# A change to a kernel

A Trainium2 kernel in raw Bass. Each change is traced through the code before it is run; then its result is given, and at the end why.

## The inputs

From the reference program:

~~~python
D_MODEL = 1024
BATCH = 1
SEQ = 512
DEPTH = 1
DEC_BATCH = 1
DEC_SEQ = 1024
PAST_LEN = 128
GRID_W = 64
N_Q_HEADS = 16
N_KV_HEADS = 4
HEAD_DIM = 64
Q_BLOCK = 128
ROPE_THETA = 10000.0
AXIS_DIM = HEAD_DIM // 2
Q_WIDTH = N_Q_HEADS * HEAD_DIM
KV_WIDTH = N_KV_HEADS * HEAD_DIM
SSM_WIDTH = 512
SSM_GROUP = 16
N_SSM_GROUPS = SSM_WIDTH // SSM_GROUP
SSM_STATE = 64
N_DIRECTIONS = 2
STEP_MIN = 1e-3
STEP_MAX = 1e-1
D_FF = 4 * D_MODEL
EPS = 1e-6
IN_WIDTH = Q_WIDTH + 2 * KV_WIDTH + SSM_WIDTH + 2 * D_MODEL
SPLIT_POINTS = (
    Q_WIDTH,
    Q_WIDTH + KV_WIDTH,
    Q_WIDTH + 2 * KV_WIDTH,
    Q_WIDTH + 2 * KV_WIDTH + SSM_WIDTH,
    Q_WIDTH + 2 * KV_WIDTH + SSM_WIDTH + D_MODEL,
)
kernel_name = "hybrid_gated_s5_axial_gqa_encoder"
_drawn_inputs = setup_inputs
def setup_inputs(seed: int = 0) -> dict:
    key = jax.random.key(seed)
    ks = jax.random.split(key, 24)
    f32 = jnp.float32
    def normal(k, shape, scale):
        return jax.random.normal(k, shape, f32) * scale
    n_idx = jnp.arange(SSM_STATE, dtype=f32)
    lam_shape = (DEPTH, N_DIRECTIONS, N_SSM_GROUPS, SSM_STATE)
    return {
        "x_prompt": jax.random.normal(ks[0], (BATCH, SEQ, D_MODEL), f32),
        "x_sample": jax.random.normal(ks[1], (DEC_BATCH, DEC_SEQ, D_MODEL), f32),
        "norm_mix": 1.0 + normal(ks[2], (DEPTH, D_MODEL), 0.02),
        "w_in": normal(ks[3], (DEPTH, D_MODEL, IN_WIDTH), D_MODEL ** -0.5),
        "q_norm": 1.0 + normal(ks[4], (DEPTH, HEAD_DIM), 0.02),
        "k_norm": 1.0 + normal(ks[5], (DEPTH, HEAD_DIM), 0.02),
        "w_attn_proj": normal(ks[6], (DEPTH, Q_WIDTH, D_MODEL), Q_WIDTH ** -0.5),
        "ssm_lambda_re": -0.5 + normal(ks[7], lam_shape, 0.01),
        "ssm_lambda_im": math.pi * n_idx + normal(ks[8], lam_shape, 0.01),
        "ssm_log_step": jax.random.uniform(ks[9], (DEPTH, N_DIRECTIONS, N_SSM_GROUPS), f32,
                                           math.log(STEP_MIN), math.log(STEP_MAX)),
        "ssm_b_re": normal(ks[10], (DEPTH, N_DIRECTIONS, N_SSM_GROUPS, SSM_STATE, SSM_GROUP), SSM_GROUP ** -0.5),
        "ssm_b_im": normal(ks[11], (DEPTH, N_DIRECTIONS, N_SSM_GROUPS, SSM_STATE, SSM_GROUP), SSM_GROUP ** -0.5),
        "ssm_c_re": normal(ks[12], (DEPTH, N_DIRECTIONS, N_SSM_GROUPS, SSM_GROUP, SSM_STATE), SSM_STATE ** -0.5),
        "ssm_c_im": normal(ks[13], (DEPTH, N_DIRECTIONS, N_SSM_GROUPS, SSM_GROUP, SSM_STATE), SSM_STATE ** -0.5),
        "ssm_d": normal(ks[14], (DEPTH, SSM_WIDTH), 1.0),
        "w_glu_a": normal(ks[15], (DEPTH, SSM_WIDTH, D_MODEL), SSM_WIDTH ** -0.5),
        "w_glu_b": normal(ks[16], (DEPTH, SSM_WIDTH, D_MODEL), SSM_WIDTH ** -0.5),
        "w_out": normal(ks[17], (DEPTH, D_MODEL, D_MODEL), D_MODEL ** -0.5),
        "norm_mlp": 1.0 + normal(ks[18], (DEPTH, D_MODEL), 0.02),
        "w_ff1": normal(ks[19], (DEPTH, D_MODEL, D_FF), D_MODEL ** -0.5),
        "w_ff2": normal(ks[20], (DEPTH, D_FF, D_MODEL), D_FF ** -0.5),
    }
def setup_inputs(seed=0):
    import zlib
    import numpy as np
    out = dict(_drawn_inputs(seed))
    spreads = {}
    factors = {'norm_mix': 8.0, 'q_norm': 8.0, 'k_norm': 8.0, 'ssm_lambda_re': 8.0, 'norm_mlp': 3.251}
    for name, (base, spread) in spreads.items():
        noise = np.random.default_rng([zlib.crc32(name.encode()), seed]).standard_normal(out[name].shape)
        drawn = base * np.exp(spread * noise) if base else spread * noise
        out[name] = __import__('jax').numpy.asarray(drawn.astype(out[name].dtype))
    for name, factor in factors.items():
        out[name] = (out[name] * factor).astype(out[name].dtype)
    return out
~~~

## The kernel

This version passes the check below. Parts that the changes do not touch are left out, as marked.

~~~python
import math
from dataclasses import dataclass
from contextlib import ExitStack
import numpy as np
import concourse.bass as bass
from concourse import mybir
ALU = mybir.AluOpType
ACT = mybir.ActivationFunctionType
AX = mybir.AxisListType
F32 = mybir.dt.float32
F32R = mybir.dt.float32r
F16 = mybir.dt.float16
BF16 = mybir.dt.bfloat16
P = 128
D_MODEL = 1024
D_FF = 4096
HEAD = 64
NQ, NKV = 16, 4
LEN_A, LEN_B = 512, 1024
TOK = LEN_A + LEN_B
BLK = 512
# ... lines 22 to 27 left out
GROUPS, GC, STATE = 32, 16, 64
# ... lines 29 to 35 left out
def three_products(pe, out, whi, wlo, xhi, xlo, start, stop):
    pe.matmul(out, whi, xhi, start=start, stop=False)
    pe.matmul(out, whi, xlo, start=False, stop=False)
    return pe.matmul(out, wlo, xhi, start=False, stop=stop)
SWAP = [i ^ 1 for i in range(32)]
QK_T = V_T
CH_A, CH_B = LEN_A // CHUNK, LEN_B // CHUNK
NCH = CH_A + CH_B
BATCH = 4
TWO_PI = 2 * math.pi
C1 = 6.28125
C2 = float((np.float32(TWO_PI - C1).view(np.uint32) & np.uint32(0xfffff000)).view(np.float32))
C3 = TWO_PI - C1 - C2
ROUND = 1.5 * 2.0 ** 23
# ... lines 50 to 55 stand in the diff
class Stores:
    def __init__(self, nc, ctx):
        sem = lambda name: ctx.enter_context(nc.semaphore(name))
        self.u_v = [sem(f"stored_u_v{s}") for s in range(2)]
        self.gates = [sem(f"stored_gates{c}") for c in range(NBLK)]
        self.y = sem("stored_y")
        self.turn = sem("turn")
        self.attention = [sem(f"stored_attention{s}") for s in range(2)]
        self.stage = [ctx.enter_context(nc.sbuf_tensor(f"stage{s}", [P, TOK], F32)) for s in range(2)]
@dataclass
class Counted:
    sem: object
    base: int
    def wait(self, eng, n):
        eng.wait_ge(self.sem, self.base + n)
class Twice:
# ... lines 72 to 76 left out
    def again(self):
        x = [[Counted(s, 16 if b < 2 else 32) for s in self.x_in[b]] for b in range(NBLK)]
        rest = [Counted(s, n) for s, n in ((self.gain_in, 16), (self.ones_in, 64), (self.rope_in, 16),
                                           (self.par_in, 64), (self.cc_in, 16), (self.b_in, 16))]
        return x, rest
class Middle:
    def __init__(self, nc, ctx, st):
# ... lines 84 to 94 left out
        first, second = f32(block[0])[:, half:half + 2 * LEN_A], f32(block[2])
        self.v_raw = [[t_of[:, t * n:(t + 1) * n] for t in range(2)] for t_of, n in ((first, LEN_A), (second, LEN_B))]
        self.nmax = [st.stage[1][:, 16 * s:16 * s + BLK // P // 2].bitcast(F16) for s in range(NKV)]
        self.inverse = st.stage[1][:, 64:64 + 2 * (BLK // P)].rearrange("p (s j) -> p s j", s=2)
# ... lines 99 to 114 left out
    def load_first_keys(self, sp, roped, landed, tok, h0, h1):
        for rows in (0, HEAD):
            sp.dma_start(self.k1[rows:rows + HEAD, h0:h1, tok],
                         roped[0, NQ + h0:NQ + h1, :, tok].rearrange("h d n -> d h n")
                         ).then_inc(landed, 16)
    def load_low_keys(self, sp, roped, n, tok, h0, h1):
        sp.dma_start(self.k2[0:HEAD, h0:h1, tok],
# ... lines 122 to 125 left out
    def turn_v(self, pe, bank, i):
        c, t = divmod(i, 2)
        raw = self.v_raw[0 if c == 0 else 1][t]
        for j in range(4):
            kt = j if c == 0 else 4 * (c - 1) + j
            mm = pe.transpose(bank[:, j * P:(j + 1) * P], raw[:, kt * P:(kt + 1) * P], self.ident[:])
        mm.then_inc(self.v_turned, 1)
    def load_q(self, sp, roped, kv, head, blk):
        tok = bass.ds(blk * BLK, BLK)
        hi, lo = roped[0][head][:, tok], roped[1][head][:, tok]
        sp.dma_start(self.q1[kv][0:HEAD], hi).then_inc(self.q_in[kv], 16)
        sp.dma_start(self.q1[kv][HEAD:P], lo).then_inc(self.q_in[kv], 16)
        sp.dma_start(self.q2[kv][0:HEAD], hi).then_inc(self.q_in[kv], 16)
    def place_max(self, eng, u, s):
        eng.wait_ge(self.max_found, 4 * u + (2 + BLK // P))
        eng.dma_start(self.q2[s][HEAD:HEAD + 1].rearrange("o (p j) -> o p j", p=P),
# ... lines 142 to 144 left out
class Ahead:
    N_MIX = 6
    def __init__(self, nc, ctx, mid):
        sb = lambda name, shape, dt=F32: ctx.enter_context(nc.sbuf_tensor(name, shape, dt))
        sem = lambda name: ctx.enter_context(nc.semaphore(name))
        with nc.sbuf_tensor("a_v", [P, TOK // P, NKV, V_ROW + HEAD], F16) as self.v:
            pass
        with nc.sbuf_tensor("t_merge", [P, 6, BLK], F32) as self.merge:
# ... lines 153 to 155 left out
        self.over = sb("t_over", [P, 288])
# ... lines 157 to 164 left out
        self.gn = self.over[:, 280:280 + KD]
        self.eps = mid.eps
        self.quotient = sb("a_quotient", [P, 4, BLK])
        self.by_query = [self.quotient[:, s].rearrange("p (j c) -> p j c", c=P) for s in range(2)]
        self.inverse = mid.inverse
        self.pv_done = sem("a_pv_done")
        self.summed_up = sem("a_summed_up")
        self.turned = sem("a_turned")
        self.moved = sem("a_moved")
        self.normed = sem("a_normed")
# ... lines 175 to 196 left out
    def low(self, dve, c, k):
        _, hi, lo = self.chunk(c)
        dve.wait_ge(self.mixhi_ready, c + 1)
        half = dve.tensor_tensor(lo[:, k], f32(lo[:, k]), f32(hi[:, k]), ALU.subtract)
# ... lines 201 to 221 left out
        G, at = GROUPS, 0
# ... lines 223 to 256 left out
def project(nc, block, st, sh, twice, x_t, w_in, gain, ones_d, qk_gain, head_mean_d, tables_d, lam_d, step_d, b_d, c_d, d_d,
            sign_d, ident_d, proj, roped):
    with ExitStack() as ctx:
        sb = lambda name, shape, dt=F32: ctx.enter_context(nc.sbuf_tensor(name, shape, dt))
        sem = lambda name: ctx.enter_context(nc.semaphore(name))
        x_hi, x_lo, rs, w_raw, w_hi, w_lo, stage = sh.x_hi, sh.x_lo, sh.rs, sh.w_raw, sh.w_hi, sh.w_lo, st.stage
# ... lines 263 to 277 left out
        late = [stage[i % 2][:, i // 2 * BLK:(i // 2 + 1) * BLK] for i in (0, 2, 1, 3, 4, 5)]
# ... lines 279 to 370 left out
        def has(i, r, behind, own):
            return own if r >= 0 else behind
        @block.sync
        def _(sp):
# ... lines 375 to 407 left out
            def place(i, k):
                t = k + 6 if k < 0 else k
                head = 4 * i + (2 * (t // NBLK) - (4 if k < 0 else 0))
                return bass.ds(head * HEAD, P), cols(t % NBLK)
            rows_of = lambda l: roped[l].rearrange("h d n -> (h d) n")
            def pair(i, behind, own):
                for r in range(6):
# ... lines 415 to 419 left out
                    if has(i, k, behind, own):
# ... lines 421 to 424 left out
                    if has(i, k, behind, own):
                        rows, tok = place(i, k)
                        sp.wait_ge(hi_ready, 6 * i + (k + 1))
                        sp.dma_start(rows_of(0)[rows, tok], r_hi[:, k % 2]).then_inc(hi_out[k % 2], 16)
                        sp.wait_ge(lo_ready, 6 * i + (k + 1))
                        sp.dma_start(rows_of(1)[rows, tok], r_lo[:, k % 2]).then_inc(lo_out[k % 2], 16)
                if behind and not own:
                    sp.dma_start(bb_in, b_d).then_inc(b_in, 16)
                for s in range(1 if is_last(i) else 2) if not own else ():
# ... lines 434 to 436 left out
                    sp.dma_start(proj[2 * i + s], stage[s][:]).then_inc(stored[s], 16)
# ... lines 438 to 445 left out
        def _(act):
# ... lines 447 to 491 left out
            def pair(i, behind, own):
# ... lines 493 to 496 left out
                if behind and not own:
# ... lines 498 to 503 left out
                for r in range(6):
                    k = r - SUM_LAG
                    if has(i, k, behind, own):
# ... lines 507 to 510 left out
                    if has(i, r, behind, own):
# ... lines 512 to 514 left out
                        act.activation(sw[:, r % 2], stage[r // 3][:, cols(r % 3)],
# ... lines 516 to 522 left out
                    if has(i, k, behind, own):
# ... lines 524 to 531 left out
                if behind and not own:
                    for s in range(2):
                        act.wait_ge(angle_ready, 2 + s)
                        act.activation(stage[s][:], stage[s][:], ACT.Copy,
# ... lines 536 to 541 left out
        def _(pool):
# ... lines 543 to 549 left out
            def cmul(out, a, b, t):
# ... lines 551 to 555 left out
                tt(out[1], t[2], t[3], ALU.add)
# ... lines 557 to 576 left out
            tt(fac[:, 0], T4[1], T4[2], ALU.add)
# ... lines 578 to 585 left out
            tt(wf[:, 0], T4[0], T4[1], ALU.add)
# ... lines 587 to 596 left out
            tt(turn[:, 0, 1], unit[:, 3, 1], sign[:, 0:1].broadcast_to([P, G]), ALU.mult)
# ... lines 598 to 602 left out
            for j in range(4):
                n = 1 << j
                t_re, t_im = (turn[:, j, x].unsqueeze(2).broadcast_to([P, G, n]) for x in range(2))
# ... lines 606 to 613 left out
                tt(im[:, :, n:2 * n], im[:, :, n:2 * n], c, ALU.add)
            factors_made.append(n_link[0])
        @block.vector
        def _(dve):
# ... lines 618 to 631 left out
            def add_square(b, k):
# ... lines 633 to 635 left out
                dve.tensor_tensor(sq_sum[:, b % 2], sq_sum[:, b % 2], squares[k - 1],
                                  ALU.add).then_inc(sq_added, 1)
# ... lines 638 to 650 left out
            def gain_sizes():
                dve.wait_ge(x_mean, 1)
                link(dve.tensor_reduce(gain_turned[:, 0:1], mean[0:2, 0, 0:P], AX.X, ALU.max, apply_absolute_value=True))
                dve.tensor_tensor(gain_turned[:, 2:4], sh.ident[0:2, 0:2], gain_turned[:, 0:1].broadcast_to([2, 2]),
                                  ALU.mult).then_inc(eps_set, 1)
            def scale_gains():
                dve.wait_ge(x_mean, 2)
                size = power_of_two(gain_size, 0, mean[:, 1, 0:2])
                inverse = gain_size[:, 6:8]
                link(dve.reciprocal(inverse, size))
                link(dve.scalar_tensor_tensor(head_gain[:], inverse, ROPED_TOP / D_MODEL, head_gain[:], ALU.mult, ALU.mult))
                dve.scalar_tensor_tensor(sh.score_scale, size[:, 0:1], HEAD ** -0.5 * (D_MODEL / ROPED_TOP) ** 2,
# ... lines 663 to 687 left out
            def cosine(i, k, kind):
# ... lines 689 to 693 left out
                u = stage[k % 6 // 3][:, tok]
# ... lines 695 to 698 left out
            def sine_sum(i, k):
# ... lines 700 to 704 left out
                dve.tensor_tensor(qn[:, s], stage[k % 6 // 3][:, tok], sw[:, s], ALU.add).then_inc(sum_ready, 1)
# ... lines 706 to 709 left out
            def v_sizes(i, s):
                dve.wait_ge(evicted, 6 * i + (6 + 3 * s + 3))
                t = v_size[:, s]
                link(dve.tensor_reduce(t[:, 0:1], stage[s][:], AX.X, ALU.max, apply_absolute_value=True))
# ... lines 714 to 718 left out
                dve.reciprocal(sh.v_scale[:, s:s + 1], sh.v_unscale[:, s:s + 1]).then_inc(angle_ready, 1)
            def pair(i, behind, own, kinds=(0, 0), rows=range(6)):
                first = is_first(i)
                for r in rows:
                    s, b = divmod(r, NBLK)
                    dve.wait_ge(summed, 6 * i + (r + 1))
                    if b == 0 and not own and not (isinstance(i, int) and i == QK_PAIRS):
# ... lines 726 to 728 left out
                    dve.tensor_tensor(stage[s][:, cols(b)], acc[:, r], rs[:, cols(b)],
                                      ALU.mult).then_inc(evicted, 1)
                    if behind and not own and b == NBLK - 1:
# ... lines 732 to 735 left out
                    if has(i, k - 1, behind, own):
                        sine_sum(i, k - 1)
                    if has(i, k, behind, own):
                        cosine(i, k, kinds[int(k >= 0)])
                    if has(i, k - 1, behind, own):
                        low_half(i, k - 1)
                    if has(i, r, behind, own):
# ... lines 743 to 745 left out
            def input_matrices():
                f2, w2 = (tuple(t[:, i].unsqueeze(2).broadcast_to([P, G, GC]) for i in range(2)) for t in (fac, wf))
# ... lines 748 to 750 left out
                for out, a, f in ((sh.bbar, bb_in, f2), (sh.bw, sh.bbar, w2)):
                    for i, (x_, y_, op) in enumerate(((0, 1, ALU.subtract), (1, 0, ALU.add))):
# ... lines 753 to 756 left out
            def angles():
# ... lines 758 to 761 left out
                link(dve.tensor_scalar(T[0], z[:, 1], 1 / TWO_PI, ROUND, ALU.mult, ALU.add))
                link(dve.tensor_scalar(T[0], T[0], -ROUND, None, ALU.add))
                link(dve.scalar_tensor_tensor(ang[:, 0], T[0], -C1, z[:, 1], ALU.mult, ALU.add))
                link(dve.scalar_tensor_tensor(ang[:, 0], T[0], -C2, ang[:, 0], ALU.mult, ALU.add))
                link(dve.scalar_tensor_tensor(ang[:, 0], T[0], -C3, ang[:, 0], ALU.mult, ALU.add))
# ... lines 767 to 770 left out
                link(dve.tensor_tensor(T[3], T[1], T[2], ALU.add))
                dve.reciprocal(lam_sq[:], T[3]).then_inc(angle_ready, 1)
# ... lines 773 to 779 left out
            for i in range(QK_PAIRS + 1, PAIRS_):
                if i == PAIRS_ - 1:
                    input_matrices()
                pair(i, False, False, rows=range(4 if i == PAIRS_ - 1 else 6))
        def last_eviction(dve, r):
            dve.wait_ge(summed, 6 * (PAIRS_ - 1) + r + 1)
            dve.tensor_tensor(stage[1][:, cols(r - NBLK)], acc[:, r], rs[:, cols(r - NBLK)],
                              ALU.mult).then_inc(evicted, 1)
        @block.tensor
        def _(pe):
# ... lines 790 to 806 left out
            def pair(i, behind, own):
                first = is_first(i)
                for r in range(6):
# ... lines 810 to 836 left out
                    for k in means_due(i, r):
                        if has(i, k, behind, own):
# ... lines 839 to 843 left out
def gates_and_states(nc, block, st, sh, mid, ps, w_in, proj, mix, roped, lag_d, bw_d, done):
    with ExitStack() as ctx:
# ... lines 846 to 848 left out
        W = BATCH * 8 * GC
# ... lines 850 to 866 left out
        u = [groups(st.stage[1][:, i * N:(i + 1) * N]) for i in range(2)]
        rot = [rot_even[:], st.stage[0][:].rearrange("p (x g k) -> p x g k", x=2, g=BATCH)]
# ... lines 869 to 871 left out
        wide = [lags(t[:, 0:W]) for t in gt]
        in_t = [lags(gs[i][:, 0:W]) for i in range(2)]
        in_rows = [gs[i][:, 0:W].rearrange("p (g n) -> p g n", g=BATCH) for i in range(2)]
        at = 3 * N
# ... lines 876 to 878 left out
        S_BANK, Y_BANK, G_BANK = 0, 4, 6
# ... lines 880 to 925 left out
        def _(sp):
# ... lines 927 to 945 left out
            def load_rows(b):
                after = b.next()
                sp.wait_ge(in_ready, b.times(1, 1))
                for l in range(CHUNK):
                    rows = slice(l * GC, (l + 1) * GC)
                    sp.dma_start(lag_rows[rows], lag_d[l, :, group_slice(after)].rearrange(
                        "x g n -> x (g n)").unsqueeze(0).broadcast_to([GC, 2, W])).then_inc(rows_in.sem, 16)
                    sp.dma_start(bw_rows[rows], bw_d[:, :, group_slice(after)].rearrange(
# ... lines 954 to 960 left out
            for c in range(NBLK):
# ... lines 962 to 966 left out
                sp.dma_start(proj[GA_T - 1][:, cols(c)], st.stage[1][:, cols(c)]).then_inc(st.u_v[1], 16)
# ... lines 968 to 1017 left out
        def _(act):
# ... lines 1019 to 1035 left out
            def decays(b, first):
# ... lines 1037 to 1039 left out
                for rows, k0 in ((slice(0, 64), 1), (slice(64, 128), 0)):
                    for k1, n in ((k0, CH_A - 1), (CH_A + k0, CH_B - 1)):
                        act.activation(decay[rows, :, k1:k1 + n],
                                       ratio_b[rows].unsqueeze(2).broadcast_to([64, BATCH, n]),
# ... lines 1044 to 1078 left out
            act.activation(st.stage[0][:], sh.rs[:], ACT.Copy).then_inc(evicted, 1)
# ... lines 1080 to 1082 left out
        def _(pool):
# ... lines 1084 to 1086 left out
            def rotations(b, part):
# ... lines 1088 to 1095 left out
                for j in ((0, 1), (2,), ())[part]:
                    n = POWERS[j]
                    t_re, t_im = (turn_b[:, j, x].unsqueeze(2).broadcast_to([P, BATCH, n]) for x in range(2))
# ... lines 1099 to 1105 left out
                    link(pool.tensor_tensor(top_im, top_im, c, ALU.add))
# ... lines 1107 to 1134 left out
            for kv in range(NKV):
                pool.wait_ge(summed, BATCHES * GB - 2 + kv // 2)
                pool.memset(mid.q2[kv][HEAD:P], 0.0).then_inc(mid.ones_set, 1)
            pool.memset(mid.k2[HEAD:P, :, 0:LEN_A], 1.0).then_inc(mid.ones_set, 1)
# ... lines 1139 to 1141 left out
        def _(dve):
# ... lines 1143 to 1153 left out
            def parameters(b, first=False):
# ... lines 1155 to 1158 left out
                power = lambda t, i: t[:, :, i].rearrange("p l g -> p g l").unsqueeze(3).broadcast_to(full)
                chan = lambda t, x: t[:, x, gsl].unsqueeze(2).broadcast_to(full)
                p_in = p_lag[:, ::-1]
                if first:
                    tt(wide[0], power(p_in, 0), chan(sh.bw, 0), ALU.mult)
                    tt(wide[1], power(p_in, 1), chan(sh.bw, 1), ALU.mult)
                    tt(in_t[0], wide[0], wide[1], ALU.subtract)
                    tt(wide[0], power(p_in, 0), chan(sh.bw, 1), ALU.mult)
                    tt(wide[1], power(p_in, 1), chan(sh.bw, 0), ALU.mult)
                    dve.tensor_tensor(in_t[1], wide[0], wide[1], ALU.add).then_inc(in_ready, 1)
                else:
# ... lines 1170 to 1175 left out
                    dve.tensor_tensor(gs[1][:, 0:W], gt[0][:, 0:W], gt[1][:, 0:W], ALU.add).then_inc(in_ready, 1)
# ... lines 1177 to 1182 left out
                for rows, c0 in ((slice(0, 64), 0), (slice(64, 128), 32)):
                    link(dve.tensor_copy(bbar_b[rows, :, :, c0:c0 + GC], sh.bbar[rows, :, gsl]))
                tt(diag[:], sh.ident[0:GC, 0:GC].unsqueeze(1).broadcast_to([GC, BATCH, GC]),
                   sh.dd[:, gsl].unsqueeze(2).broadcast_to([GC, BATCH, GC]), ALU.mult)
                dve.wait_ge(y_done, b.times(1, 1))
                tt(wide[0], power(p_lag, 0), chan(sh.cc, 0), ALU.mult)
                tt(wide[1], power(p_lag, 1), chan(sh.cc, 1), ALU.mult)
                tt(out_w[:, 0], wide[0], wide[1], ALU.subtract)
                tt(wide[0], power(p_lag, 0), chan(sh.cc, 1), ALU.mult)
                tt(wide[1], power(p_lag, 1), chan(sh.cc, 0), ALU.mult)
                dve.scalar_tensor_tensor(out_w[:, 1], wide[0], -1.0, wide[1], ALU.mult,
                                         ALU.subtract).then_inc(out_ready, 1)
                dve.wait_ge(out_ready, b.times(1, 1))
            def states(b):
# ... lines 1197 to 1201 left out
                tt(gin[0], gin[0], gt[0], ALU.add)
# ... lines 1203 to 1210 left out
                tt(resp[:, :, 7], bwd[:, :, 7], resp[:, :, 7], ALU.add)
                dve.tensor_tensor(resp[:, :, 7], resp[:, :, 7], diag[:], ALU.add).then_inc(resp_ready, 1)
                dec = decay[:].rearrange("p g k -> p (g k)")
                dve.wait_ge(decay_ready, b.times(4, 4))
                for i in range(2):
                    link(dve.tensor_tensor_scan(gs[i][0:64, 2:N + 2], dec[0:64], gin[i][0:64],
                                                0.0, ALU.mult, ALU.add))
                    link(dve.tensor_tensor_scan(gs[i][64:128, 0:N][:, ::-1], dec[64:128][:, ::-1],
                                                gin[i][64:128][:, ::-1], 0.0, ALU.mult, ALU.add))
                    ent = groups(gs[i][:, 1:N + 1])
                    for rows, k0 in ((slice(0, 64), 0), (slice(0, 64), CH_A),
                                     (slice(64, 128), CH_A - 1), (slice(64, 128), NCH - 1)):
                        link(dve.memset(ent[rows, :, k0:k0 + 1], 0.0))
# ... lines 1224 to 1229 left out
                dve.tensor_tensor(gin[1], gt[0], gt[1], ALU.add).then_inc(h_ready, 1)
# ... lines 1231 to 1261 left out
        def _(pe):
# ... lines 1263 to 1289 left out
            def batch(b, first, last):
# ... lines 1291 to 1309 left out
                for j in range(BATCH):
                    for x in range(2):
                        rows = in_w[:, x, j] if first else in_rows[x][:, j]
                        mm = pe.matmul(ps[:, S_BANK + j, x * NCH:(x + 1) * NCH], rows, u[b.par][:, j],
# ... lines 1314 to 1348 left out
            pe.wait_ge(mid.v_in, 32)
            pe.wait_ge(mid.max_found, 2 + 4)
            for i in range(2):
                mid.turn_v(pe, ps[:, S_BANK + 2 + i], i)
QKP = 4
LAG = 3
def attention(nc, block, st, mid, fore, ps, proj, roped, mix_y, mix, mix_t, w_tail):
    with ExitStack() as ctx:
        sb = lambda name, shape, dt=F32: ctx.enter_context(nc.sbuf_tensor(name, shape, dt))
        sem = lambda name: ctx.enter_context(nc.semaphore(name))
        k1, k2, q1, q2, nmax = mid.k1, mid.k2, mid.q1, mid.q2, mid.nmax
        v = fore.v
        v1, v2 = v[:, :, :, 0:HEAD], v[:, :, :, V_ROW:]
# ... lines 1362 to 1367 stand in the diff
        k_first_in, k_in, ones_set = mid.k_first_in, mid.k_in, mid.ones_set
        v_turned = mid.v_turned
        q_in, nmax_in, max_mm, max_found = mid.q_in, mid.nmax_in, mid.max_mm, mid.max_found
        stored = st.attention
        v1_ready = sem("a_v1_ready")
        v2_ready = sem("a_v2_ready")
        scored = sem("a_scored")
        exp_done = mid.exp_done
        plo_dve, plo_pool = sem("a_plo_dve"), sem("a_plo_pool")
        pv_done = fore.pv_done
        summed_up, turned, moved, normed = fore.summed_up, fore.turned, fore.moved, fore.normed
        class Seq:
            def __init__(self, u0, s0, n, iters, kt0, blk0):
                self.u0, self.s0, self.n, self.iters, self.kt0, self.blk0 = u0, s0, n, iters, kt0, blk0
        A = Seq(0, 0, LEN_A // P, 4, 0, 0)
# ... lines 1383 to 1396 left out
        def four(sq, it, kv, kt):
            return it * sq.n + (sq.s0 + kv * sq.n + kt) // QKP
        THIRD_ON_DVE = STEPS // QKP - 4
# ... lines 1400 to 1406 left out
            elif s == 1:
                eng.wait_ge(plo_dve, quad + (1 if back else 2))
            else:
                eng.wait_ge(plo_pool, 3 * quad + ((0, None, 1, 2)[s] + (1 if back else 4)))
        V_TURN = {(1, 2): 2, (1, 3): 3, (2, 2): 4, (2, 3): 5}
        V_SPLIT = {(0, 1): 1, (1, 2): 2, (1, 3): 3, (2, 2): 4, (2, 3): 5}
        def v_part(table, sq, it, kv, kt):
            return table.get((kv, kt)) if sq is A and isinstance(it, int) and it == 0 else None
        def v_place(t, i):
            c, half = divmod(i, 2)
            return t[:, 4 * c:4 * c + 4, 2 * half:2 * half + 2]
        def pairs_before(sq, it, kv):
            return it * 2 + (sq.u0 + kv) // 2
        HIGH = {(kv, kt): 2 * kv + kt // 4 for kv in range(4) for kt in (2, 6)}
# ... lines 1421 to 1432 stand in the diff
                mm = pe.transpose(ps[:, O_BANK + 1, j * P:(j + 1) * P], by_query[t][:, j], mid.ident[:])
            mm.then_inc(turned, 1)
        v_from = lambda i: ps[:, V_BANK[i]].rearrange("p (c h d) -> p c h d", c=4, h=2)
        def next_seq(sq, last, kv):
            if not (last and kv >= 2):
                return sq
            return B if sq is A else None
        @block.sync
        def _(sp):
            def store(pair, t, head, blk):
                sp.wait_ge(moved, pair + 2)
                for half in range(2):
                    sp.dma_start(mix[head + NKV * half][:, bass.ds(blk * BLK, BLK)],
                                 o[t][half * HEAD:(half + 1) * HEAD]).then_inc(stored[t], 16)
            last_y = st.stage[1][:, BATCH * NCH:2 * BATCH * NCH].rearrange("p (g k) -> p g k", g=BATCH)
# ... lines 1448 to 1462 left out
            def last_stage(kv):
                if kv == 0:
                    sp.wait_ge(pv_done, QKP + B.s0)
# ... lines 1466 to 1508 left out
        def _(pool):
            pool.memset(v[:, :, :, HEAD:V_ROW], 1.0).then_inc(ones_set, 1)
            pool.wait_ge(ones_set, NKV + 2)
            pool.memset(k2[HEAD:P, :, LEN_A:TOK], 1.0).then_inc(ones_set, 1)
# ... lines 1513 to 1515 left out
            def four_steps(i, third_on_dve=False):
                for s in (0, 2, 3)[:2 if third_on_dve else 3]:
                    pool.wait_ge(exp_done, QKP * i + (s + 3))
                    pool.wait_ge(pv_done, QKP * i + (s + 1))
                    pool.tensor_tensor(p_lo[s][:], p32[s][:], p_hi[s],
                                       ALU.subtract).then_inc(plo_pool, 1)
            FOURS, FIRST_B = STEPS // QKP, B.s0 // QKP
# ... lines 1523 to 1536 left out
        def _(act):
# ... lines 1538 to 1542 left out
            act.wait_ge(summed_up, 1)
            for c in range(NBLK):
                act.wait_ge(st.gates[c], 16 * (2 * KD) + 16)
            def move(pair, t, before):
# ... lines 1547 to 1549 left out
                act.activation(o[t][:], ps[:, O_BANK + 1], ACT.Copy, scale=mid.v_unscale[:, t:t + 1]).then_inc(moved, 1)
            for sq in SEQS:
                def iteration(it, last):
                    for kv in range(NKV):
                        for kt in range(sq.n):
                            step = it * (4 * sq.n) + (sq.s0 + kv * sq.n + kt)
                            act.wait_ge(scored, step + 1)
                            wait_plo(act, four(sq, it, kv, kt), kt % QKP, True)
                            act.wait_ge(pv_done, step + 1)
                            act.activation(p32[kt % QKP][:], ps[:, ST_BANK + kt % 2], ACT.Exp, bias=mid.p_top,
# ... lines 1560 to 1583 left out
        def _(dve):
            dve.sem_inc(normed, 2)
            dve.sem_inc(plo_dve, 1)
            dve.memset(mid.p_top, math.log(P_TOP)).then_inc(summed_up, 1)
# ... lines 1588 to 1595 left out
            def low_v(i):
                if i == 0:
                    dve.wait_ge(summed_up, 2)
                else:
                    dve.wait_ge(v1_ready, i)
                dve.tensor_tensor(v_place(v2, i), v_from(i), v_place(v1, i),
# ... lines 1602 to 1608 left out
            dve.tensor_copy(v_place(v1, 0), v_from(0)).then_inc(summed_up, 1)
            low_v(0)
            for sq in SEQS:
                def iteration(it, last):
                    for kv in range(NKV):
                        for kt in range(sq.n):
                            step = it * (4 * sq.n) + (sq.s0 + kv * sq.n + kt)
                            if kt % QKP == 2:
                                dve.wait_ge(exp_done, step + 2)
                                dve.wait_ge(pv_done, step)
                                dve.tensor_tensor(p_lo[1][:], p32[1][:], p_hi[1],
                                                  ALU.subtract).then_inc(plo_dve, 1)
                            if sq is B and last and kt % QKP == 0 and four(sq, it, kv, kt) > THIRD_ON_DVE:
                                dve.wait_ge(exp_done, step + 2)
                                dve.wait_ge(pv_done, step)
                                dve.tensor_tensor(p_lo[3][:], p32[3][:], p_hi[3],
# ... lines 1625 to 1632 left out
                            if d:
                                dve.wait_ge(pv_done, step + (1 + QKP - LAG))
# ... lines 1635 to 1637 left out
                                per = sq.n // 4
                                if kt % per == per - 1:
                                    find_max(ahead, it * 4 + (sq.u0 + kv + 2), (kv + 2) % 4, kt // per)
                for_iterations(dve, sq, iteration)
                if sq is B:
                    dve.wait_ge(exp_done, STEPS + 2)
                    dve.wait_ge(pv_done, STEPS)
                    dve.tensor_tensor(p_lo[3][:], p32[3][:], p_hi[3], ALU.subtract).then_inc(plo_dve, 1)
        def output(pe, sq, unit, pair, s, kt, step, quad):
            pe.wait_ge(exp_done, step + 3)
            if kt == 0:
                pe.wait_ge(normed, unit + 1)
                if s % 2:
# ... lines 1651 to 1662 stand in the diff
                               stop=last, skip_group_check=True)
            mm.then_inc(pv_done, 1)
        @block.tensor
        def _(pe):
            pe.sem_inc(pv_done, QKP)
            pe.sem_inc(turned, 2)
            def max_part(sq, u, s, kt):
                per = sq.n // 4
                j, half = divmod(kt, per)
                if half == 0:
                    pe.wait_ge(max_found, 4 * u + (j - 1 if sq is A else j + 1))
                bank = MX_BANK + (j if sq is A else 2 * (j % 2) + half)
                key0 = (sq.kt0 + 4 * half) * P
                mm = pe.matmul(ps[:, bank], mid.max_query(s, j),
# ... lines 1677 to 1811 left out
def tail(nc, block, st, fore, twice, ps, mix, proj, x1_d, normed_d, quart_d, x_t, w_tail, gain, ones_d, y_t,
         mid, last_unit):
    with ExitStack() as ctx, ExitStack() as merge_ctx:
# ... lines 1815 to 1829 left out
        with nc.sbuf_tensor("f_t", [P, 3 + KH, QN], F32) as first_t:
            pass
        third = fsb("f_a2", [P, 10, QN], F32R)
        strip, strip_t4 = st.stage[0][:, 2 * QN:].rearrange("p (r c) -> p r c", c=STRIP), fore.over[:, 0:STRIP]
        rs2 = st.stage[1][:, 0:BLK]
        snap = [st.stage[1][:, BLK + i * QN:BLK + (i + 1) * QN] for i in range(2)] + [fore.snap[:]]
        A_BANK, G_BANK, O_BANK, MEAN = 0, 4, 2, 2
# ... lines 1837 to 1848 left out
        own, freed_by, lent_free = {}, {}, {}
        def take(pg, spare):
            own[pg] = {SPLIT[i]: spare[i][0] for i in range(7)}
            freed_by[pg] = [spare[i][1] for i in range(7)]
        def spare_of(h, g):
            sb = h * 2 * FF_GROUPS + 2 * g + 1
            return [(own[h * FF_PAIRS + p][d], ("f2", 2 * (7 * sb + d + 1))) for d in range(7) for p in (2 * g, 2 * g + 1)]
# ... lines 1856 to 1876 left out
        ATTENTION_READ = QKP + NQ * (LEN_A // P + (LEN_B // P) * (LEN_B // BLK))
# ... lines 1878 to 1905 left out
        again, rest = twice.again()
# ... lines 1907 to 1909 left out
        snapped, c_done, mixed_lo, mixed, f1_done, r_done = rest
# ... lines 1911 to 1937 left out
        def stage_at(kt):
            return st.stage[(kt + 1) % 2]
# ... lines 1940 to 1961 left out
        def aside(pg):
            return snap[2] if pg % FF_PAIRS == FF_PAIRS - 1 else st.stage[0][:, pg % 2 * QN:pg % 2 * QN + QN]
# ... lines 1964 to 1988 left out
        for i, it in enumerate(f2_items):
            for j in range(2):
                bank, cell = f2_bank(sb_of(it), it.d, j), (it.half, *cell_of(it, j))
                bank_before[i, j], cell_before[i, j] = last_in_bank.get(bank), last_in_cell.get(cell)
                last_in_bank[bank] = last_in_cell[cell] = 2 * i + j + 1
        @block.sync
        def _(sp):
# ... lines 1996 to 2008 left out
            def last_store():
                sp.wait_ge(fore.moved, LAST_PAIR + 2)
                sp.dma_start(ones[:], ones_d).then_inc(const_in, 16)
                for half in range(2):
                    sp.dma_start(mix[0:8].rearrange("t p n -> (t p) n").rearrange("(h d) n -> h d n", d=HEAD)
                                 [NQ - 1 - NKV * (1 - half)][:, TOK - BLK:TOK],
                                 fore.o[t_last][half * HEAD:(half + 1) * HEAD]).then_inc(st.attention[t_last], 16)
# ... lines 2016 to 2200 left out
        def _(act):
# ... lines 2202 to 2292 left out
            def split_high(pg, i):
# ... lines 2294 to 2299 left out
                act.activation(own[pg][d][0], value(pg, d), ACT.Copy).then_inc(ahi_ready, 1)
# ... lines 2301 to 2313 left out
            for t in range(END + 2):
                if 1 < t < END - 3:
                    f_high(t + 3)
                for pg, d in feed.pairs_near(t, 1, 3):
# ... lines 2318 to 2325 left out
                    bank = (X_BANK + pg % 2, W_BANK, X_BANK + pg % 2)[d - 1]
                    act.activation(snap[d - 1], ps[:, bank, 0:QN], ACT.Copy).then_inc(snapped.sem, 1)
# ... lines 2328 to 2341 left out
                for m in SQUARES.get(t + 1, ()):
                    act.wait_ge(x1_ready, LAST * KD + KD + 2)
                    act.wait_ge(sq_step, LAST * (KD + 1) + m + 2)
                    act.activation(ps[:, O_BANK + m % 2], x1[:, m], ACT.Square).then_inc(sq_ready, 1)
# ... lines 2346 to 2352 left out
        def _(dve):
# ... lines 2354 to 2363 left out
            def scale_gates(b, i, s):
                x_rs = st.stage[0][:, blk_of(b)]
                dve.wait_ge(g_in[s], b * (8 * KD) + 16 * i + 16)
                dve.tensor_tensor(g_raw[s][:], g_raw[s][:], x_rs.unsqueeze(1).broadcast_to([P, 2, BLK]),
# ... lines 2368 to 2411 left out
            def weight_sum(q, i):
# ... lines 2413 to 2420 left out
                if i == 0:
                    dve.tensor_tensor(out[0], a21, a22, ALU.add).then_inc(s_ready.sem, 1)
# ... lines 2423 to 2430 left out
            def add_squares(m):
                dve.wait_ge(sq_ready, LAST * KD + m + 1)
                if m == 0:
                    mixed_lo.wait(dve, 6 * KH)
                    dve.tensor_copy(rs2, ps[:, O_BANK]).then_inc(sq_step, 1)
                else:
                    dve.wait_ge(sq_step, LAST * (KD + 1) + m + 3)
                    dve.tensor_tensor(rs2, ps[:, O_BANK + m % 2], rs2, ALU.add).then_inc(sq_step, 1)
            def evict(t, j):
# ... lines 2440 to 2447 left out
                dve.tensor_tensor(to, ps[:, f2_bank(sb_of(it), it.d, j), 0:QN], to, ALU.add).then_inc(f2_added, 1)
            def split_low(pg, d):
                i = SPLIT.index(d)
                dve.wait_ge(ahi_ready, 7 * pg + i + 1)
                dve.tensor_tensor(own[pg][d][1], value(pg, d), f32(own[pg][d][0]),
                                  ALU.subtract).then_inc(alo_ready, 1)
            def combine(pg, d):
# ... lines 2455 to 2462 left out
                elif d == T2:
                    dve.wait_ge(alo_ready, 7 * pg + 4)
                    dve.tensor_tensor(u, u, y, ALU.add).then_inc(t_done, 1)
# ... lines 2466 to 2486 left out
            for b in range(NBLK):
                for m in range(KD):
# ... lines 2489 to 2503 left out
                    dve.tensor_tensor(tc[s][:], ta[s][:], tb[s][:], ALU.add).then_inc(merged32, 1)
# ... lines 2505 to 2519 left out
                for m in range(KD):
# ... lines 2521 to 2537 left out
                    dve.tensor_tensor(x1[:, m], ps[:, O_BANK + s], x1[:, m], ALU.add).then_inc(x1_ready, 1)
                    if b < LAST:
                        dve.wait_ge(sq_ready, b * KD + m + 1)
                        dve.wait_ge(sq_step, b * (KD + 1) + m + 3)
                        dve.tensor_tensor(rs[:], rs[:], sgb[s][:], ALU.add).then_inc(sq_step, 1)
                        if m < N_MIX:
                            mix_low(b + 1, m, g_raw[m % 2][:])
            for t in range(END + 3):
                if 0 < t <= END and feed.items[t - 1].kind == "f2":
                    evict(t - 1, 1)
                for pg, d in feed.pairs_near(t, 4, 6):
                    x, w, y, z12, z22 = (ps[:, k, 0:QN] for k in (X_BANK + pg % 2, W_BANK, Y_BANK, A12_BANK, A22_BANK))
                    f1_done.wait(dve, 7 * pg + d)
                    if d == 4:
# ... lines 2552 to 2554 left out
                        dve.tensor_tensor(z12, w, snap[2], ALU.add).then_inc(c_done.sem, 1)
                    elif d == 5:
                        dve.tensor_tensor(z22, x, snap[1], ALU.add).then_inc(c_done.sem, 1)
                    else:
                        dve.tensor_tensor(y, y, snap[0], ALU.add).then_inc(c_done.sem, 1)
# ... lines 2560 to 2577 left out
        def _(pe):
# ... lines 2579 to 2582 left out
            def product(bank, s, x_hi, x_lo, k0=0, n=KD, each=None, done=True):
                for k in range(n):
                    if each:
                        each(k)
                    mm = three_products(pe, ps[:, bank], w_hi[s][:, k0 + k], w_lo[s][:, k0 + k],
# ... lines 2588 to 2594 left out
            for b in range(NBLK):
# ... lines 2596 to 2612 left out
                for m in range(KD):
# ... lines 2614 to 2618 left out
                    product(O_BANK + s, s, a_hi[0], a_lo[0], each=(
                        lambda k: pe.wait_ge(mlo_ready, b * KD + k + 2)) if m == 0 else None)
            for t in range(END):
# ... lines 2622 to 2624 left out
                if it.kind == "f1":
# ... lines 2626 to 2647 left out
                    bank, fresh = ((x, True), (W_BANK, True), (x, False), (W_BANK, False), (x, False), (Y_BANK, True),
                                   (x, False))[d]
                    for k in range(KH):
                        out, last = ps[:, bank, 0:QN], k == KH - 1
                        x_hi, x_lo = place[it.half][d, k, 0], place[it.half][d, k, 1]
                        pe.matmul(out, ring_hi[s][:, k], x_hi, start=fresh and k == 0, stop=False,
                                  skip_group_check=True)
                        pe.matmul(out, ring_hi[s][:, k], x_lo, start=False, stop=False, skip_group_check=True)
                        mm = pe.matmul(out, ring_lo[s][:, k], x_hi, start=False, stop=last, skip_group_check=True)
# ... lines 2657 to 2659 left out
                else:
# ... lines 2661 to 2668 left out
                    for j in range(2):
# ... lines 2670 to 2674 left out
                        for r in range(2):
                            (x_hi, x_lo), k = own[pairs[r]][d], 2 * j + r
                            pe.matmul(out, ring_hi[s][:, k], x_hi, start=d in (0, 1, 5) and r == 0, stop=False,
                                      skip_group_check=True)
                            pe.matmul(out, ring_hi[s][:, k], x_lo, start=False, stop=False, skip_group_check=True)
                            mm = pe.matmul(out, ring_lo[s][:, k], x_hi, start=False, stop=r == 1,
                                           skip_group_check=True)
                        mm.then_inc(f2_done, 1)
def encoder_layer(nc, ap, y_t):
    scratch = lambda name, shape: nc.dram_tensor(name, shape, F32).ap()
    proj = scratch("proj_scratch", [PROJ_T, P, TOK])
    roped = nc.dram_tensor("roped_scratch", [2, NQ + NKV, HEAD, TOK], F16).ap()
# ... lines 2687 to 2690 left out
    with ExitStack() as sems:
        st = Stores(nc, sems)
# ... lines 2693 to 2698 left out
        with nc.Block() as block:
# ... lines 2700 to 2706 left out
            last_unit = attention(nc, block, st, mid, fore, banks, proj, roped, by_channel(mix[8:12]),
                                     mix[0:8].rearrange("t p n -> (t p) n").rearrange("(h d) n -> h d n", d=HEAD),
# ... lines 2709 to 2724 left out
def rope_tables():
    axis = HEAD // 2
# ... lines 2727 to 2736 left out
def layouts(v):
# ... lines 2738 to 2742 left out
    return {
# ... lines 2744 to 2756 left out
        "head_mean": lay(np.kron(np.eye(2), np.full((HEAD, HEAD), 1.0 / HEAD)).astype(np.float32)),
# ... lines 2758 to 2776 left out
~~~

## The check

Each version is built for the chip and then run in the instruction-level simulator with its race detector on. The run must end, and the outputs must be finite and agree with the reference within bounds. A version can fail by a data race, a semaphore race, a deadlock, NaN or inf, wrong values, a read of memory that it has not written, or a refusal by the build. The simulator fills memory that was never written with NaN and refuses most reads of bytes that still belong to an earlier tile.

## Change 1, to the kernel above

~~~diff
--- before.py
+++ after.py
@@ -50,6 +50,8 @@
 ROPED_TOP, V_TOP = 8.0, 2.0 ** 12
 P_TOP = 16.0
 V_ROW = HEAD + 2
+W_ROW = V_ROW + HEAD
+LOWS_AT = 128
 HALF = TOK // 2
 QN = HALF // 2
 KH = KD // 2
@@ -1362,6 +1364,7 @@
         p32 = [sb(f"a_p32{s}", [P, BLK]) for s in range(QKP)]
         p_hi = [t[:].bitcast(BF16).rearrange("p (n half) -> p n half", half=2)[:, :, 1] for t in p32]
         p_lo = [sb(f"a_plo{s}", [P, BLK], F16) for s in range(QKP)]
+        lows = st.stage[1][:, LOWS_AT:LOWS_AT + 3 * HEAD].rearrange("p (j c) -> p j c", c=HEAD)
         by_query, inverse, o = fore.by_query, fore.inverse, fore.o
         ST_BANK, O_BANK, MX_BANK = 0, 2, 4
         V_BANK = (O_BANK, O_BANK + 1, MX_BANK, MX_BANK + 1, MX_BANK, MX_BANK + 1)
@@ -1421,12 +1424,19 @@
         LOW = {(2, 1): 0, (2, 5): 1, (3, 1): 2, (3, 5): 3}
         W_HIGH = {(1, 3): 0, (2, 3): 1}
         def average(dve, u, s, t):
-            bank = ps[:, O_BANK + s, 0:BLK // P * V_ROW].rearrange("p (j c) -> p j c", c=V_ROW)
-            dve.reciprocal(inverse[:, s], bank[:, :, HEAD]).then_inc(summed_up, 1)
-            dve.wait_ge(summed_up, u + 3)
-            dve.tensor_tensor(by_query[t][:, :, s * HEAD:(s + 1) * HEAD], bank[:, :, 0:HEAD],
-                              inverse[:, s].unsqueeze(2).broadcast_to([P, BLK // P, HEAD]),
-                              ALU.mult).then_inc(normed, 1)
+            J = BLK // P
+            wide = ps[:, O_BANK + s, 0:(J - 1) * W_ROW].rearrange("p (j c) -> p j c", c=W_ROW)
+            rest = ps[:, O_BANK + s, (J - 1) * W_ROW:(J - 1) * W_ROW + HEAD]
+            sums_of = ps[:, O_BANK + s, HEAD:HEAD + (J - 1) * W_ROW + 1:W_ROW]
+            own = by_query[t][:, :, s * HEAD:(s + 1) * HEAD]
+            over = inverse[:, s].unsqueeze(2).broadcast_to([P, J, HEAD])
+            dve.reciprocal(inverse[:, s], sums_of).then_inc(summed_up, 1)
+            dve.wait_ge(summed_up, 3 * u + 3)
+            dve.tensor_tensor(lows[:], wide[:, :, V_ROW:], over[:, 0:J - 1], ALU.mult).then_inc(summed_up, 1)
+            dve.tensor_tensor(own[:, 0:J - 1], wide[:, :, 0:HEAD], over[:, 0:J - 1], ALU.mult).then_inc(summed_up, 1)
+            dve.tensor_tensor(own[:, J - 1], rest, over[:, J - 1], ALU.mult)
+            dve.wait_ge(summed_up, 3 * u + 5)
+            dve.tensor_tensor(own[:, 0:J - 1], own[:, 0:J - 1], lows[:], ALU.add).then_inc(normed, 1)
         def turn_outputs(pe, u, t):
             pe.wait_ge(normed, u + 3)
             for j in range(BLK // P):
@@ -1651,12 +1661,15 @@
                     pe.wait_ge(moved, pair + 1)
             first, last, tile = kt == 0, kt == sq.n - 1, sq.kt0 + kt
             rows = [slice(j * P, (j + 1) * P) for j in range(BLK // P)]
-            out = [ps[:, O_BANK + s % 2, j * V_ROW:j * V_ROW + HEAD + 1] for j in range(BLK // P)]
-            for j in range(BLK // P):
-                pe.matmul(out[j], p_hi[kt % QKP][:, rows[j]], v[:, tile, s, 0:HEAD + 1], start=first and j == 0,
-                          stop=False, skip_group_check=True)
-                pe.matmul(out[j][:, 0:HEAD], p_hi[kt % QKP][:, rows[j]], v2[:, tile, s], start=False,
-                          stop=False, skip_group_check=True)
+            out = [ps[:, O_BANK + s % 2, j * W_ROW:j * W_ROW + HEAD + 1] for j in range(BLK // P)]
+            for j in range(BLK // P - 1):
+                pe.matmul(ps[:, O_BANK + s % 2, j * W_ROW:(j + 1) * W_ROW], p_hi[kt % QKP][:, rows[j]], v[:, tile, s],
+                          start=first and j == 0, stop=False, skip_group_check=True)
+            j = BLK // P - 1
+            pe.matmul(out[j], p_hi[kt % QKP][:, rows[j]], v[:, tile, s, 0:HEAD + 1], start=False,
+                      stop=False, skip_group_check=True)
+            pe.matmul(out[j][:, 0:HEAD], p_hi[kt % QKP][:, rows[j]], v2[:, tile, s], start=False,
+                      stop=False, skip_group_check=True)
             wait_plo(pe, quad, kt % QKP, False)
             for j in range(BLK // P):
                 mm = pe.matmul(out[j], p_lo[kt % QKP][:, rows[j]], v[:, tile, s, 0:HEAD + 1], start=False,
~~~

### Trace

1. Hunks in order.
 - Constants: `W_ROW = V_ROW + HEAD` = 66 + 64 = 130; `LOWS_AT = 128`.
 - New view `lows`: `st.stage[1]` columns 128 to 319, shape [P, 3, 64], F32.
 - `average`: the reciprocal reads a strided PSUM view; two added products, one added sum; `summed_up` goes from 1 to 3 increments per unit; `normed` moves to the last sum.
 - `output`: banks `O_BANK + s % 2`, with row stride 130 instead of 66; for j = 0..2 one 130-column matmul replaces the pair; j = 3 keeps the pair.

2. Bank layout. Slots start at 0, 130, 260 and 390. The first three end at 390, and the last is 390 to 454, because `out[3]` is 65 wide. 455 fp32 is 1820 bytes, within the 2 KiB bank. Each matmul has at most 130 output columns.

3. Does `v[:, tile, s]` have the expected 130 columns? `a_v` is `[P, TOK // P, NKV, V_ROW + HEAD]`, with `v1 = v[..., 0:HEAD]`, ones set by `pool.memset(v[:, :, :, HEAD:V_ROW], 1.0)`, and `v2 = v[..., V_ROW:]`. So columns 0 to 63 are high, 64 and 65 are ones, and 66 to 129 are low. Every column has a writer, column 65 included. The wide read needs v2 one instruction earlier than before; the removed code had no wait between the v1 and v2 matmuls, so whatever guards v2 already stood ahead of both.

4. Accumulation flags, first trip (kt = 0). j = 0 has start=True and clears the bits of the whole bank, as the Trainium skill's PSUM page says, then writes columns 0 to 129. j = 1 and j = 2 find clear bits and overwrite. j = 3 writes 390 to 454 over clear bits, then its v2 matmul adds on 390 to 453. The p_lo matmuls add onto `out[j]`, 65 columns with bits already set. A middle trip has no start and adds everywhere. On the last, stop is set by the p_lo matmul, with `skip_group_check=True`. Columns 66 to 129 of a wide slot hold only p_hi times v2, exactly the term formerly added into 0 to 63.

5. Are the average's indices right? `wide` is 0:390 as [P, 3, 130]; `wide[:, :, V_ROW:]` is [P, 3, 64], equal to `lows` and `over[:, 0:3]`. `sums_of` is 64:455:130, giving 64, 194, 324, 454: four elements for the four of `inverse[:, s]`. `rest` is 390:454, with own[:, 3] and over[:, 3] all [P, 64]. The arithmetic is high/sum plus low/sum for j < 3, and the already combined quotient for j = 3. It matches.

6. Operand rules. Each product has one PSUM input and one SBUF input; the last sum has two SBUF inputs, both from partition 0. Outputs are F32 in SBUF. No two-PSUM-input instruction appears, and start quadrants agree.

7. Semaphore values. Before unit 0, `summed_up` has 1 from the `p_top` memset and 1 from the `v_place(v1, 0)` copy, so 2. Unit u starts at 3u + 2. The reciprocal brings 3u + 3, met by the wait 3u + 3, so `inverse` is complete. `lows` gives 3u + 4 and own[0:3] gives 3u + 5; the wait 3u + 5 covers both inputs of the sum. For u = 0: 3, then 5. For u = 1 the start is 5, then 6 and 8. For u = 47 the start is 143, then 144 and 146. All these increments come from DVE, in its queue, so no deadlock arises. The other printed waits, `act.wait_ge(summed_up, 1)` and low_v's 2, are met before unit 0. Any unit-counted wait on it in left-out lines cannot be judged.

8. The j = 3 product has no increment of its own. Could `turn_outputs`, waiting `normed, u + 3`, read own[:, 3] early? `normed` is raised by the sum, which follows the product in DVE's queue. The skill's VectorE page says ordinarily the next op does not start until the pipe has emptied, but adds that an op which is not held starts earlier, and that this is no visibility fence for a following DVE read. Here the following DVE op reads only own[0:3], not own[:, 3]. The consumer elsewhere waits on the completion of a later instruction of a strict FIFO, and that instruction itself waits on 3u + 5. Residual doubt is small: the printed material does not show how the detector credits an earlier DVE op without its own increment.

9. The same question for PSUM reuse. PE opens unit u after `normed, unit + 1`. With the initial 2, this needs units through u - 2 averaged, and that is the last unit on the same bank. All reads of the bank, `rest` included, precede the increment in DVE order. On the odd bank `turn_outputs` waits for unit u's own `normed`, and the next odd unit waits for `moved`. Reading columns up to 454 enlarges only the footprint in a bank already guarded whole by those waits. That holds for these two users.

10. Is `st.stage[1][:, 128:320]` free? `nmax` uses 16*s to 16*s + 2, ending at 50; `inverse` is 64 to 71. `last_y` starts at BATCH * NCH: 128 rows of l*GC give CHUNK = 8, NCH = 192, so 768 to 1535. None meets 128 to 319. `u[0]` (0 to 767) belongs to the preceding stage; `nmax` and `inverse` lie inside it, and DVE already writes them after its use. Tail's `rs2` covers 0 to 511, but is written by DVE in `add_squares`, later in the same queue and behind that function's waits on `sq_ready` and `mixed_lo`. Any left-out load into this stage (`last_stage`, `stage_at`) is unseen; one covering the whole stage would also cover `inverse`.

11. Reuse of `lows` across units. Unit u + 1 writes it after unit u's sum read it, on the same engine in order, with the reciprocal and its wait between. For `own`, the old first write to `by_query[t]` needed the earlier transposes done; the new writes stand at the same place in the caller, after the same waits, and the caller is unchanged.

12. Weighing. Layout, flags, counts, shapes and bytes all agree. The riskiest new access is the scratch at stage columns 128 to 319, closed on the printed lines by `inverse` ending at column 72 and `last_y` starting at 768; next is the j = 3 product, closed by the `normed` increment on the sum behind it. The forecast is a pass, with left-out users of the stage and of `summed_up` as the remaining risk.

Verdict before the run: it passes the check (chance of passing: 82 in 100).

### Result

The version passed the check.

## Why change 1 passed

A near version was refused by the build:

~~~text
AssertionError: tensor_tensor: in0 and in1 cannot both be in PSUM; an instruction reads at most one non-scalar input from PSUM (copy one to SBUF first)
  line 1388, in for_iterations: body(0, False)
  line 1641, in iteration: normalise(it, sq.u0 + kv - d)
  line 1613, in normalise: average(dve, it * 4 + off, s, t)
  line 1432, in average: dve.tensor_tensor(own[:, 0:J - 1], wide[:, :, 0:HEAD], wide[:, :, V_ROW:], ALU.add).then_inc(summed_up, 1)
~~~

From that version to this one:

~~~diff
--- before.py
+++ after.py
@@ -52,4 +52,5 @@
 V_ROW = HEAD + 2
 W_ROW = V_ROW + HEAD
+LOWS_AT = 128
 HALF = TOK // 2
 QN = HALF // 2
@@ -1364,4 +1365,5 @@
         p_hi = [t[:].bitcast(BF16).rearrange("p (n half) -> p n half", half=2)[:, :, 1] for t in p32]
         p_lo = [sb(f"a_plo{s}", [P, BLK], F16) for s in range(QKP)]
+        lows = st.stage[1][:, LOWS_AT:LOWS_AT + 3 * HEAD].rearrange("p (j c) -> p j c", c=HEAD)
         by_query, inverse, o = fore.by_query, fore.inverse, fore.o
         ST_BANK, O_BANK, MX_BANK = 0, 2, 4
@@ -1430,8 +1432,10 @@
             over = inverse[:, s].unsqueeze(2).broadcast_to([P, J, HEAD])
             dve.reciprocal(inverse[:, s], sums_of).then_inc(summed_up, 1)
-            dve.tensor_tensor(own[:, 0:J - 1], wide[:, :, 0:HEAD], wide[:, :, V_ROW:], ALU.add).then_inc(summed_up, 1)
-            dve.wait_ge(summed_up, 2 * u + 4)
+            dve.wait_ge(summed_up, 3 * u + 3)
+            dve.tensor_tensor(lows[:], wide[:, :, V_ROW:], over[:, 0:J - 1], ALU.mult).then_inc(summed_up, 1)
+            dve.tensor_tensor(own[:, 0:J - 1], wide[:, :, 0:HEAD], over[:, 0:J - 1], ALU.mult).then_inc(summed_up, 1)
             dve.tensor_tensor(own[:, J - 1], rest, over[:, J - 1], ALU.mult)
-            dve.tensor_tensor(own[:, 0:J - 1], own[:, 0:J - 1], over[:, 0:J - 1], ALU.mult).then_inc(normed, 1)
+            dve.wait_ge(summed_up, 3 * u + 5)
+            dve.tensor_tensor(own[:, 0:J - 1], own[:, 0:J - 1], lows[:], ALU.add).then_inc(normed, 1)
         def turn_outputs(pe, u, t):
             pe.wait_ge(normed, u + 3)
~~~

Splitting the low-half product into its own 64 columns leaves two halves of one bank to be added, and that is where the version could most easily have broken. Both halves lie in PSUM, under `O_BANK + s`, and the builder's message states the rule: an instruction reads at most one non-scalar input from PSUM. The Trainium skill's PSUM page says the same of VectorE, and that the chip would read the second such input as zeros without an error.

The near version added `wide[:, :, 0:HEAD]` and `wide[:, :, V_ROW:]` directly, and the message names that line.

Here each product pairs one PSUM view with `over`, which is in SBUF: `lows` takes the low half, `own[:, 0:J - 1]` the high half, and `own[:, J - 1]` the slot that is already combined. The last sum reads only `own` and `lows`, both in SBUF.

Order is held by `dve.wait_ge(summed_up, 3 * u + 3)` before `inverse` is read and `dve.wait_ge(summed_up, 3 * u + 5)` before the sum: unit u starts at 3u + 2 and adds three. `lows` is columns 128 to 319 of `st.stage[1]`, past `inverse` (64 to 71) and before `last_y` (from 768).

A run without either wait: not run.

The trace in hindsight. The forecast was right. Step 6 decided it: each product has one PSUM input, and the sum has none, which is the rule the near version broke. Step 7's counts 3u + 3 and 3u + 5 recount, up to 144 and 146 for u = 47. 

Steps 10 and 11 rested partly on left-out lines: the loads into `st.stage[1]` and the waits in the caller. Step 8's doubt, the j = 3 product without an increment of its own, is settled for the checker by the pass, as is the unseen use of the stage columns and of `summed_up`; for the chip it settles nothing.

To carry over. When one wide matmul replaces two accumulating ones, so that partial results must be added afterwards, check that no single vector instruction takes both parts from PSUM as two non-scalar inputs, and recount the waits on the semaphore that gained increments.
